# Decoder layer: feed-forwards, windowed attention, state-space mixer and memory attention

A Trainium2 kernel in Tile, and a series of changes to it. Each change is traced through the code, then its result is given.

The kernel runs three chunks of 352 tokens through a feed-forward, a mixer that joins block attention with a state-space path, attention over a memory, and a second feed-forward. `stage` brings a weight in by DMA, `loadw` splits it into a rounded `F32R` part and a remainder, and `mm3` sums three matmul passes over these halves in a PSUM bank. `rstd` sums squares over partitions with matmuls against `ones`, finds the reciprocal root on Vector with `rsqrt`, and spreads it back over 128 partitions with matmuls against `ident`. Most large activations live in the slots `K(0)` to `K(3)` and in the `X` tiles; PSUM pools are released and reopened between phases. Tile derives the semaphores and slot waits from the accesses, while `at` and `later` only set the priority among ready instructions.

## The inputs

The reference program's inputs, by name, type and shape:

~~~text
x_prompt: float32 [1, 1024, 1024]
x_sample: float32 [8, 4, 1024]
state_ssm_re: float32 [8, 32, 64]
state_ssm_im: float32 [8, 32, 64]
cache_swa_k: float32 [8, 128, 2, 64]
cache_swa_v: float32 [8, 128, 2, 64]
cache_mem_k: float32 [8, 256, 4, 256]
cache_mem_v: float32 [8, 256, 4, 256]
mem_prompt: float32 [1, 256, 1024]
ffn1_pre_g: float32 [1024]
ffn1_w_gate: float32 [1024, 2816]
ffn1_w_up: float32 [1024, 2816]
ffn1_w_down: float32 [2816, 1024]
ffn1_post_g: float32 [1024]
mix_pre_g: float32 [1024]
w_in: float32 [1024, 1280]
ssm_a_re: float32 [32, 64]
ssm_a_im: float32 [32, 64]
ssm_log_step: float32 [32]
ssm_b_re: float32 [32, 64, 16]
ssm_b_im: float32 [32, 64, 16]
ssm_c_re: float32 [32, 16, 64]
ssm_c_im: float32 [32, 16, 64]
ssm_d: float32 [512]
ssm_w_glu: float32 [512, 512]
ssm_b_glu: float32 [512]
attn_sinks: float32 [8]
ssm_out_g: float32 [512]
attn_out_g: float32 [512]
w_out: float32 [1024, 1024]
mix_post_g: float32 [1024]
mem_norm_g: float32 [1024]
w_mem_q: float32 [1024, 1024]
w_mem_k: float32 [1024, 1024]
w_mem_v: float32 [1024, 1024]
w_mem_o: float32 [1024, 1024]
xa_pre_g: float32 [1024]
xa_post_g: float32 [1024]
ffn2_pre_g: float32 [1024]
ffn2_w_gate: float32 [1024, 2816]
ffn2_w_up: float32 [1024, 2816]
ffn2_w_down: float32 [2816, 1024]
ffn2_post_g: float32 [1024]
~~~

## The kernel

This version passes the check below. Parts that the changes do not touch are left out, as marked.

~~~python
import math
from contextlib import contextmanager
import concourse.bass as bass
import concourse.tile as tile
from concourse import mybir
F32 = mybir.dt.float32
F32R = mybir.dt.float32r
I32 = mybir.dt.int32
AF = mybir.ActivationFunctionType
ALU = mybir.AluOpType
AX = mybir.AxisListType
PSUM = bass.MemoryType.PSUM
NT = 352
NP = 1024
NTOK = 1056
NH = 22
EPS = 1e-6
ORDER = (2, 0, 1)
P_ATT, P_U, P_SSM, P_SWA, P_MEM, P_GLU = 10000, 20000, 0, 15000, 30000, 25000
MAGIC = 12582912.0
PASSES = ((0, 0), (0, 1), (1, 0))
G_FFN1_PRE, G_FFN1_POST, G_MIX_PRE, G_MIX_POST, G_XA_PRE, G_XA_POST, G_FFN2_PRE, G_FFN2_POST, G_MEM, G_CAT = range(10)
SP_W, SP_WS, SP_M, SP_C, SP_CS, SP_COS, SP_SIN, SP_N = 0, 64, 192, 320, 464, 592, 720, 848
def decoder_step(tc, a, o, dbg=None, upto=99):
    nc = tc.nc
    v, sc, gp, pe, sy = nc.vector, nc.scalar, nc.gpsimd, nc.tensor, nc.sync
    dbg = dbg or {}
    def pool(name, side):
        return tc.alloc_tile_pool(name=name, bufs=1, side=side, reuse_waits="tile")
    const = pool("const", "left")
    wp = pool("wp", "left")
    sm = pool("sm", "left")
    pbase = tc.alloc_tile_pool(name="pbase", bufs=1, space=PSUM)
    ps = [tc.alloc_tile_pool(name="psum", bufs=1, space=PSUM)]
    xp = [pool("x1", "left")]
    kp_ = pool("keep", "right")
    rp = [pool("f1", "right")]
    def X(t, shape=(128, 8, NT), dtype=F32R):
        return xp[0].tile(list(shape), dtype, name=f"X{t}", tag=f"X{t}", bufs=2)
    def R(tag, shape, bufs=1, dtype=F32, p=None):
        return (p or rp[0]).tile(list(shape), dtype, name=tag, tag=tag, bufs=bufs)
    def K(i):
        return kp_.tile([128, 2816], F32, name=f"K{i}", tag=f"K{i}", bufs=1)
    def K8(i):
        return K(i).rearrange("p (k n) -> p k n", n=NT)
    def Q(n=NT):
        return sm.tile([128, NT], F32, name="q", tag="q", bufs=3)[:, :n]
    def S(n=NT):
        return sm.tile([128, NT], F32, name="sq", tag="sq", bufs=2)[:, :n]
    def tiny(w=8, tag="ti", bufs=12):
        return sm.tile([128, 8], F32, name=tag, tag=tag, bufs=bufs)[:, :w]
    turn = [ps[0]] * 6
    def bank():
        turn.append(turn.pop(0))
        return turn[-1].tile([128, 512], F32, name="mm", tag="mm", bufs=turn.count(turn[-1]))
    def pbank():
        return pbase.tile([128, 512], F32, name="px", tag="px", bufs=2)
    def wbank(tag, bufs=1):
        return ps[0].tile([128, 512], F32, name=tag, tag=tag, bufs=bufs)
    def at(base):
        tc.cur_priority = base
    @contextmanager
    def later(n):
        here = tc.cur_priority
        tc.cur_priority = here + n
        yield
        tc.cur_priority = here
    def cload(p, name, shape):
        t = p.tile(shape, F32, name="c_" + name)
        sy.dma_start(t, a[name])
        return t
    def scratch(name, shape):
        return tc.dram_tile(shape, F32, name=name)
    def dump(name, t):
        if name in dbg:
            sy.dma_start(dbg[name], t)
    def stage(src, raw=None):
        if raw is None:
            raw = wp.tile([128, 1024], F32, name="raw", tag="raw", bufs=2)
        sy.dma_start(raw, src)
        return raw
    def loadw(src, raw=None):
        if raw is None:
            raw = stage(src)
        w = wp.tile([128, 2, 1024], F32R, name="w", tag="w", bufs=6)
        sc.activation(w[:, 0], raw, AF.Copy)
        gp.tensor_sub(w[:, 1], raw, w[:, 0].bitcast(F32))
        return w
    def mm3(p, w, col, x, k, first, last, n=NT):
        for i, (wa, xa) in enumerate(PASSES):
            pe.matmul(p, w[:, wa, col:col + 128], x[xa][:, k, :n],
                      start=first and i == 0, stop=last and i == 2)
    def sqsum(chunks, n=NT, eng=v):
        tot = sm.tile([128, NT], F32, name="tot", tag="tot", bufs=2)[:, :n]
        for i, c in enumerate(chunks):
            if i == 0:
                sc.activation(tot, c, AF.Square)
            else:
                q = S(n)
                sc.activation(q, c, AF.Square)
                eng.tensor_add(tot, tot, q)
        return tot
    def rsqrt(ms, y, t):
        v.tensor_scalar(y.bitcast(I32), ms.bitcast(I32), -0.5, float(0x5F1FFFF9), op0=ALU.mult, op1=ALU.add)
        v.scalar_tensor_tensor(t, y, -0.703952253, y, op0=ALU.mult, op1=ALU.mult)
        v.tensor_mul(t, t, ms)
        v.scalar_tensor_tensor(y, t, 0.703952253 * 2.38924456, y, op0=ALU.add, op1=ALU.mult)
        v.tensor_mul(t, y, y)
        v.tensor_mul(t, t, ms)
        v.tensor_scalar(ms, t, 0.375, -1.25, op0=ALU.mult, op1=ALU.add)
        v.tensor_mul(t, t, ms)
        v.scalar_tensor_tensor(y, t, 1.875, y, op0=ALU.add, op1=ALU.mult)
    def rstd(tot, n=NT, factor=1.0, tag="y", bufs=2, lag=0, cols=None, p=None):
        nb = -(-n // 128)
        w = -(-n // nb)
        starts = [min(m * w, n - w) for m in range(nb)]
        p = pbank() if p is None else p
        with later(lag):
            for m, j in enumerate(starts):
                pe.matmul(p[:w, m:m + 1], tot[:, j:j + w], ones, start=True, stop=True)
        ms, r, t = tiny(nb), tiny(nb) if cols is None else cols, tiny(nb)
        v.tensor_scalar(ms[:w], p[:w, 0:nb], factor, EPS, op0=ALU.mult, op1=ALU.add)
        rsqrt(ms[:w], r[:w], t[:w])
        with later(lag // 2):
            for m, j in enumerate(starts):
                pe.matmul(p[:, 8 + j:8 + j + w], r[:w, m:m + 1].to_broadcast([w, 128]), ident[:w, :w],
                          start=True, stop=True)
        y = sm.tile([128, NT], F32, name=tag, tag=tag, bufs=bufs)[:, :n]
        sc.activation(y, p[:, 8:8 + n], AF.Copy)
        return y
    def split(x, hi, lo, lo_eng):
        sc.activation(hi, x, AF.Copy)
        lo_eng.tensor_sub(lo, x, hi.bitcast(F32))
    def gain(i, k):
        return gains[:, i * 8 + k:i * 8 + k + 1]
    def normed(x, gi, rs, hi, lo):
        t = Q()
        v.scalar_tensor_tensor(t, x, gi, rs, op0=ALU.mult, op1=ALU.mult)
        split(t, hi, lo, gp)
    def halves(t, h, gi):
        hi, lo = X(t), X(t)
        for k in range(8):
            sc.activation(hi[:, k], h[:, k], AF.Copy, scale=gain(gi, k))
            v.scalar_tensor_tensor(lo[:, k], h[:, k], gain(gi, k), hi[:, k].bitcast(F32),
                                   op0=ALU.mult, op1=ALU.subtract)
        return hi, lo
    def pre_rstd(h, lag=0, eng=v):
        return rstd(sqsum([h[:, k] for k in range(8)], eng=eng), tag="rs", bufs=3, lag=lag)
    def prenorm(t, h, gi):
        return halves(t, h, gi) + (pre_rstd(h),)
    def postnorm(y, gi, resid, alone=False):
        rs = rstd(sqsum([y[:, k] for k in range(8)]))
        for k in range(8):
            v.scalar_tensor_tensor(y[:, k], y[:, k], gain(gi, k), rs, op0=ALU.mult, op1=ALU.mult)
            (v if alone and k % 3 == 2 else gp).tensor_add(y[:, k], resid(k), y[:, k])
    def ffn(xn, wg, wu, wd, order, home, finish, filler, ready=None):
        acc = {}
        def gate_up(w, t, h, j):
            pg, pu = bank(), bank()
            for p, ww in ((pg, w[0]), (pu, w[1])):
                for k in range(8):
                    mm3(p[:, :NT], ww, k * 128, xn[t], k, k == 0, k == 7)
            s, u = R("sg", [128, NT], 2), Q()
            v.tensor_mul(s, pg[:, :NT], xn[t][2])
            sc.activation(s, s, AF.Silu)
            v.tensor_mul(u, pu[:, :NT], xn[t][2])
            v.tensor_mul(s, s, u)
            split(s, h[:, j, 0], h[:, j, 1], v)
        def down(w, t, h, first):
            if first:
                acc[t] = K8(home[t])
            for cs in (range(4), range(4, 8)):
                p = {c: bank() for c in cs}
                for j in range(2):
                    for c in cs:
                        for i, (wa, xa) in enumerate(PASSES):
                            pe.matmul(p[c][:, :NT], w[j][:, wa, c * 128:c * 128 + 128], h[:, j, xa],
                                      start=j == 0 and i == 0, stop=j == 1 and i == 2)
                for c in cs:
                    if first:
                        sc.activation(acc[t][:, c], p[c][:, :NT], AF.Copy)
                    else:
                        v.tensor_add(acc[t][:, c], acc[t][:, c], p[c][:, :NT])
        for g in range(NH // 2):
            if g == 0 and ready:
                ws, ds = ready
            else:
                ws = [(loadw(wg[2 * g + j]), loadw(wu[2 * g + j])) for j in range(2)]
                ds = [loadw(wd[2 * g + j]) for j in range(2)]
            hid = {}
            def gu(t):
                hid[t] = R("hid", [128, 2, 2, NT], 3, F32R)
                for j in range(2):
                    gate_up(ws[j], t, hid[t], j)
                    filler()
            last = g == NH // 2 - 1
            for n in (0, 1, 3, 4, 2, 5) if last else (0, 1, 3, 2, 4, 5):
                what, t = "down" if n > 2 else "gu", order[n % 3]
                if what == "gu":
                    gu(t)
                else:
                    down(ds, t, hid[t], g == 0)
                    if last:
                        finish(t, acc[t])
                    else:
                        filler()
    gains = cload(const, "gains", [128, 88])
    raws = [stage(a["wg1"][0])]
    def load_x(i, src):
        x = K8(i)
        for k in range(0, 8, 2):
            sy.dma_start(x[:, k:k + 2], src[:, k:k + 2])
        return x
    xr = {ORDER[0]: load_x(ORDER[0], a["xT"][ORDER[0]])}
    k3 = K(3)
    raws += [stage(a["wu1"][0])] + [stage(a[n][1], k3[:, 1024 * i:1024 * i + 1024]) for i, n in enumerate(("wg1", "wu1"))]
    ident = cload(const, "ident", [128, 128])
    ones = const.tile([128, 1], F32, name="ones")
    v.memset(ones, 1.0 / 1024)
    rho = const.tile([128, 32], F32, name="rho")
    for gi in (G_FFN1_POST, G_FFN2_POST):
        v.tensor_scalar(gains[:, gi * 8:gi * 8 + 8], gains[:, gi * 8:gi * 8 + 8], 0.5, None, op0=ALU.mult)
    spp = [scratch(f"sp{g}", [128, 2, SP_N]) for g in range(16)]
    spd = [spp[g // 2][:, g % 2] for g in range(32)]
    rd = scratch("rd", [128, 256])
    hd = [[scratch(f"h{i}_{t}", [128, 8, NT]) for t in range(3)] for i in range(3)]
    def memory_kv():
        def half():
            return wp.tile([128, 2, 1024], F32R, name="w", tag="w", bufs=6).rearrange(
                "p a (b n) -> p (a b) n", n=256)
        hi, lo = half(), half()
        tot = sm.tile([128, NT], F32, name="tot", tag="tot", bufs=2)[:, :256]
        for f in range(2):
            raw = wp.tile([128, 1024], F32, name="raw", tag="raw", bufs=2).rearrange("p (k n) -> p k n", n=256)
            sy.dma_start(raw, a["memT"][:, 4 * f:4 * f + 4])
            for i in range(4):
                k = 4 * f + i
                sc.activation(hi[:, k], raw[:, i], AF.Copy, scale=gain(G_MEM, k))
                v.scalar_tensor_tensor(lo[:, k], raw[:, i], gain(G_MEM, k), hi[:, k].bitcast(F32),
                                       op0=ALU.mult, op1=ALU.subtract)
                q = tot if k == 0 else S(256)
                sc.activation(q, raw[:, i], AF.Square)
                if k:
                    v.tensor_add(tot, tot, q)
        x = (hi, lo)
        rc = const.tile([128, 2], F32, name="rc")
        rs = rstd(tot, 256, cols=rc)
        for c in range(8):
            w = loadw(a["w_mem_k"][c])
            p = pbank()
            for k in range(8):
# ... lines 252 to 269 left out
    def ssm_prep():
        B = K(3)
        pos = [0]
        def take(n):
            r = B[:, pos[0]:pos[0] + n]
            pos[0] += n
            assert pos[0] <= 2816
            return r
        def tt(out, x, y, op=ALU.mult):
            v.tensor_tensor(out, x, y, op)
        def stt(out, x, s, y, op0, op1):
            v.scalar_tensor_tensor(out, x, s, y, op0=op0, op1=op1)
        def ts(out, x, s1, s2=None, op0=ALU.mult, op1=None):
            if s2 is None:
                v.tensor_scalar(out, x, s1, None, op0=op0)
            else:
                v.tensor_scalar(out, x, s1, s2, op0=op0, op1=op1)
# ... lines 287 to 289 left out
        LR = lre.rearrange("p (g j) -> p g j", j=9)
        LI = lim.rearrange("p (g j) -> p g j", j=9)
        tbc, tbs = take(224), take(224)
        TBC = tbc.rearrange("p (k g) -> p k g", g=32)
        TBS = tbs.rearrange("p (k g) -> p k g", g=32)
# ... lines 295 to 310 left out
        def phase1():
# ... lines 312 to 330 left out
            S_ = [(-1) ** i / math.factorial(2 * i + 1) for i in range(8)][::-1]
            C_ = [(-1) ** i / math.factorial(2 * i) for i in range(9)][::-1]
# ... lines 333 to 395 left out
            R = s0[:, :256].rearrange("p (g b) -> p g b", b=8)
            Q = s0[:, 256:].rearrange("p (g b) -> p g b", b=8)
# ... lines 398 to 402 left out
        def tables(q):
            pos[0] = base
            C = take(512).rearrange("p (g c) -> p g c", c=128)
            Z = take(512).rearrange("p (g c) -> p g c", c=128)
# ... lines 407 to 423 left out
        def groups(q):
            pos[0] = base
            bc = take(256)
            sy.dma_start(bc, a["ssm_bc"][q])
            B1, B2, C1, C2 = (bc[:, 64 * i:64 * i + 64].rearrange("p (g h) -> p g h", h=16) for i in range(4))
            bb, bb2, t64 = (take(64).rearrange("p (g h) -> p g h", h=16) for _ in range(3))
            gs = slice(4 * q, 4 * q + 4)
            cr = cre[:, gs][:, :, None].to_broadcast([128, 4, 16])
            ci = cim[:, gs][:, :, None].to_broadcast([128, 4, 16])
            ts(B2, B2, s1)
            ts(C1, C1, s1)
            ts(C2, C2, -1.0)
            tt(bb, B1, cr)
            tt(t64, B2, ci)
            tt(bb, bb, t64, ALU.subtract)
            tt(bb2, B2, cr)
            tt(t64, B1, ci)
            tt(bb2, bb2, t64, ALU.add)
            wt, out = take(128), take(528)
            w8, cx = out[:, 0:256], out[:, 256:528]
            clx, cls = cx[:, 0:144], cx[:, 144:272]
            t1, t2 = take(144), take(144)
            def j3(x, n=9):
                return x.rearrange("p (j h) -> p j h", h=16)[:, :n]
            for i in range(4):
                g = 4 * q + i
                def hb(x, n):
                    return x[:, i][:, None, :].to_broadcast([128, n, 16])
                def jb(x, j0, n):
                    return x[:, g, j0:j0 + n][:, :, None].to_broadcast([128, n, 16])
                tt(j3(t1), hb(C1, 9), jb(LR, 0, 9))
                tt(j3(t2), hb(C2, 9), jb(LI, 0, 9))
                tt(clx, t1, t2, ALU.add)
                tt(j3(t1, 8), hb(C2, 8), jb(LR, 1, 8))
                tt(j3(t2, 8), hb(C1, 8), jb(LI, 1, 8))
                tt(cls, t1[:, :128], t2[:, :128], ALU.subtract)
                tt(j3(t1, 8), hb(bb, 8), jb(LR, 0, 8))
                tt(j3(t2, 8), hb(bb2, 8), jb(LI, 0, 8))
                tt(wt, t1[:, :128], t2[:, :128], ALU.subtract)
                yield
                p = pbank()
                pe.transpose(p[:, 0:128], wt, ident)
                sc.activation(w8[:, 0:128], p[:, 0:128], AF.Copy)
                sc.activation(w8[:, 128:192], p[:, 0:64], AF.Copy, scale=-1.0)
                kp = sm.tile([128, 256], F32, name="kp", tag="tot", bufs=2)
                gp.memset(kp[:16, 0:128], 0.0)
                p = pbank()
                pe.matmul(p[:16, 0:128], bb[:, i], clx[:, 0:128], start=True, stop=True)
                sc.activation(kp[:16, 128:256], p[:16, 0:128], AF.Copy)
                kd = scratch(f"kp{g}", [16, 256])
                sc.dma_start(kd, kp[:16])
                src = bass.AP(tensor=kd.tensor, offset=kd.offset + 16, ap=[[16, 8], [256, 16], [1, 128]])
                sc.dma_start(spd[g][:, SP_M:SP_M + 128], src)
                sc.dma_start(spd[g][:, SP_W:SP_W + 192], w8[:, 0:192])
                sc.dma_start(spd[g][:, SP_C:SP_C + 272], cx)
                yield
        for _ in range(11):
            yield
        phase1()
        yield
        for q in range(8):
            tables(q)
            yield
            yield
            yield from groups(q)
    mid, marks = {}, {}
    def finish1(t, y):
        marks[t] = tc.cur_priority
        x = load_x(3, a["xT"][t])
        postnorm(y, G_FFN1_POST, lambda k: x[:, k])
        sc.dma_start(hd[0][t], y)
        mid[t] = prenorm(t, y, G_MIX_PRE)
    xn, ws, ds = {}, [], []
    pre = [loadw(None, raws[0])]
    for n, t in enumerate(ORDER):
        if n:
            xr[t] = load_x(t, a["xT"][t])
            xn[ORDER[n - 1]] += (pre_rstd(xr[ORDER[n - 1]]),)
        xn[t] = halves(t, xr[t], G_FFN1_PRE)
        if n == 0:
            pre += [loadw(None, r) for r in raws[1:]]
            ws = [pre[:2], pre[2:]]
        if n == 1:
            ds += [loadw(a["wd1"][0]), loadw(a["wd1"][1])]
    xn[1] += (pre_rstd(xr[1], eng=gp),)
    prep = ssm_prep()
    ffn(xn, a["wg1"], a["wu1"], a["wd1"], ORDER, (0, 1, 2), finish1, lambda: next(prep, None), (ws, ds))
    assert next(prep, 0) == 0
    for t in range(3):
        dump(f"mixn{t}", mid[t][0].bitcast(F32))
    held = []
    def end():
        for p in (rp[0], kp_, xp[0], ps[0], *held, pbase, sm, wp, const):
            p.release()
    if upto < 2:
        return end()
    rp[0].release()
    mp = rp[0] = pool("m1", "right")
    vT = mp.tile([128, NTOK + 128], F32, name="vT")
    mask = cload(mp, "mask", [128, 256])
    sinks = cload(mp, "sinks", [128, 9])
    qT = mp.tile([128, 4, NTOK], F32, name="qT")
    k2, k0 = K(2), K(0)
    kz = k2[:, :2 * NTOK].rearrange("p (g n) -> p g n", g=2)
    k1 = K(1)
    rts = [k[:, 2 * NTOK:].rearrange("p (i n) -> p i n", i=2) for k in (k2, k0, k1)]
    uT = [k0[:, :2 * NTOK].rearrange("p (i n) -> p i n", i=2)]
    def proj(w, t, p=None):
        p = bank() if p is None else p
        for k in range(8):
            mm3(p[:, :NT], w, k * 128, mid[t], k, k == 0, k == 7)
        return p[:, :NT]
    after = tc.cur_priority
    at(marks[1] - 30)
    wq = [loadw(a["w_in"][c]) for c in range(4, 10)]
    gp.memset(kz[64:128, 0, :], 0.0)
    gp.memset(kz[0:64, 1, :], 0.0)
    swap = list(range(8, 16)) + list(range(8)) + list(range(16, 32))
    def rope(x, s, rt):
        v.stream_shuffle(s, x, swap)
        gp.tensor_mul(s, s, rt[:, 1])
        v.tensor_mul(x, x, rt[:, 0])
    for t, rt in zip(ORDER, rts):
# ... lines 547 to 576 left out
    ps[0] = tc.alloc_tile_pool(name="psw", bufs=1, space=PSUM)
    base = tc.cur_priority
    at(base + P_ATT)
    def softmax_tail(sct, nh, mx, sk, width):
        nm, den, es = (tiny(8, "ta", 16) for _ in range(3))
        v.tensor_scalar(nm[:, :nh], mx[:, :nh], -1.0, None, op0=ALU.mult)
        for h in range(nh):
            sc.activation(sct[:, h], sct[:, h], AF.Exp, bias=nm[:, h:h + 1], scale=1.0, accum_out=den[:, h:h + 1])
        v.tensor_add(es[:, :nh], sk, nm[:, :nh])
        sc.activation(es[:, :nh], es[:, :nh], AF.Exp)
        v.tensor_add(den[:, :nh], den[:, :nh], es[:, :nh])
        v.reciprocal(den[:, :nh], den[:, :nh])
        for h in range(nh):
            v.tensor_scalar(sct[:, h], sct[:, h], den[:, h:h + 1], None, op0=ALU.mult)
    for b in range(9):
# ... lines 592 to 595 left out
        sc.activation(vT[:n, at_:at_ + 128], p[:n, 0:128], AF.Copy)
    def scores(b, half):
        k0, w = (b - 1) * 128, 256
        if b == 0:
# ... lines 600 to 602 left out
        mx = tiny(4, "ta", 16)
        qs = slice(b * 128, b * 128 + 128)
        for i in range(2):
            c = 2 * half + i
            p = wbank("ac", 2)
            pp = p[:, :2 * w].rearrange("p (g s) -> p g s", g=2)
            pe.matmul(pp, qT[:, c, qs], kz[:, :, k0:k0 + w], start=True, stop=True)
            for g in range(2):
                h = 2 * c + g
                v.tensor_tensor_reduce(out=st[:, 2 * i + g], in0=pp[:, g], in1=mask[:, 256 - w:256], scale=0.125,
                                       scalar=sinks[:, h:h + 1], op0=ALU.add, op1=ALU.max,
                                       accum_out=mx[:, 2 * i + g:2 * i + g + 1])
        softmax_tail(st, 4, mx, sinks[:, 4 * half:4 * half + 4], w)
        return b, half, st, k0, w, qs
    def combine(b, half, st, k0, w, qs):
        po = wbank("po")
        nb = w // 128
        for kb in range(nb):
            p = wbank("ac", 2)
            for g in range(2):
                for i in range(2):
                    pe.transpose(p[:, g * 256 + i * 128:g * 256 + i * 128 + 128],
                                 st[:, 2 * i + g, kb * 128:kb * 128 + 128], ident)
            pts.append(pts.pop(0))
            pt = pts[-1]
            (sc.activation(pt, p, AF.Copy) if kb else v.tensor_copy(pt, p))
            blk = k0 // 128 + kb
            for g in range(2):
                pe.matmul(po[64 * g:64 * g + 64, :256], vT[:, blk * 128 + 64 * g:blk * 128 + 64 * g + 64],
                          pt[:, g * 256:g * 256 + 256], start=kb == 0, stop=kb == nb - 1, tile_position=(0, 64 * g))
        sc.activation(qT[:, 2 * half:2 * half + 2, qs], po[:, :256].rearrange("p (c q) -> p c q", c=2), AF.Copy)
    def attend(blocks):
        held = None
        for b in blocks:
            for half in range(2):
                now = scores(b, half)
                if held:
                    combine(*held)
                held = now
        combine(*held)
    attend((5, 6, 7))
    mark = tc.cur_priority
    at(base + P_U)
    wu = [loadw(a["w_in"][c]) for c in range(4)]
    for t in ORDER:
        for c in range(4):
            v.tensor_mul(uT[c // 2][:, c % 2, t * NT:(t + 1) * NT], proj(wu[c], t, pbank()), mid[t][2])
    for i in range(2):
        dump(f"u{i}", uT[i])
    xp[0].release()
    sp_ = xp[0] = pool("s1", "left")
    def L(tag, shape, bufs=1):
        return sp_.tile(list(shape), F32, name=tag, tag=tag, bufs=bufs)
    s0, s4 = L("s0", [128, 256]), L("s4", [128, 256])
    sy.dma_start(s0, a["s0"][:, 0:256])
    sy.dma_start(s4, rd)
    def ssm():
        s4g = s4.rearrange("p (g b) -> p g b", b=8)
        perm = cload(sp_, "perm", [128, 128])
        us = L("us", [128, 8, 8, 16])
        gp.memset(us[:8, :, 4:8, :], 0.0)
        U, YT, YS = {}, {}, {}
        def gather(j):
            u = uT[j // 2][:, j % 2]
            ut = L("ut", [128, 8, 8, 16])
            for q in range(2):
                p = wbank("su")
                for i in range(4):
                    tau = 7 - (4 * q + i)
                    pe.transpose(p[:, i * 128:i * 128 + 128], u[:, tau:NP:8], ident)
                sc.activation(ut[:, :, 4 * q:4 * q + 4, :].rearrange("p g i h -> p i g h"),
                              p.rearrange("p (i g h) -> p i g h", i=4, h=16), AF.Copy)
            ug = U[j] = L("ug", [128, 8, 136], 2)
            for q in range(2):
                p = wbank("su")
                for i in range(4):
                    pe.transpose(p[:, i * 128:i * 128 + 128],
                                 ut[:, 4 * q + i].rearrange("p i h -> p (i h)"), ident)
                sc.activation(ug[:, 4 * q:4 * q + 4, 0:128], p.rearrange("p (g c) -> p g c", g=4), AF.Copy)
            p = wbank("su")
            for t in range(4):
                pe.transpose(p[:8, (3 - t) * 128:(3 - t) * 128 + 128], u[:, NP + t:NTOK:4], ident)
            sc.activation(us[:8, :, 0:4, :].rearrange("p g i h -> p i g h"),
                          p[:8].rearrange("p (i g h) -> p i g h", i=4, h=16), AF.Copy)
            p = wbank("su")
            for g in range(8):
                pe.transpose(p[:, g * 8:g * 8 + 8], us[:8, g].rearrange("p i h -> p (i h)"), ident[:8, :8])
            v.tensor_copy(ug[:, :, 128:136], p[:, :64].rearrange("p (g b) -> p g b", b=8))
        def advance(j, pr):
            ug, g0 = U[j], 8 * j + 2 * pr
            sp = L("sp", [128, 2, SP_N], 3)
            sy.dma_start(sp, spp[g0 // 2])
            p = wbank("sab")
            A = p[:, 0:256].rearrange("p (i c) -> p i c", c=128)
            Bq = p[:, 256:512].rearrange("p (i c) -> p i c", c=128)
            x, y, z = (L(n, [128, 2, 128]) for n in ("zx", "zy", "z"))
            zz = [L(f"zz{i}", [128, 2, 129], 2) for i in range(2)]
            for i in range(2):
                u = ug[:, 2 * pr + i, 0:128]
                pe.matmul(A[:, i], sp[:, i, SP_W:SP_W + 128], u, start=True, stop=True)
                pe.matmul(Bq[:, i], sp[:, i, SP_WS:SP_WS + 128], u, start=True, stop=True)
            v.tensor_mul(x, A, sp[:, :, SP_COS:SP_COS + 128])
            v.tensor_mul(y, Bq, sp[:, :, SP_SIN:SP_SIN + 128])
            v.tensor_add(x, x, y)
            for i in range(2):
                v.tensor_tensor_scan(z[:, i], rho[:, g0 + i:g0 + i + 1].to_broadcast([128, 128]), x[:, i],
                                     0.0, op0=ALU.mult, op1=ALU.add)
            for q, f in zip(zz, (SP_COS, SP_SIN)):
                v.memset(q[:, :, 0], 0.0)
                v.tensor_mul(q[:, :, 1:129], z, sp[:, :, f:f + 128])
            return j, pr, sp, zz
        def emit(j, pr, sp, zz):
            ug, g0 = U[j], 8 * j + 2 * pr
            if pr == 0:
                YT[j] = L("yt", [128, 8, 8, 16])
                YS[j] = L("ys", [8, 4, 8, 16])
            py = wbank("sy")
            for i in range(2):
                g = g0 + i
                ub = ug[:, 2 * pr + i, 128:136]
                pe.matmul(py[:, 384 + 8 * i:392 + 8 * i], sp[:, i, SP_W:SP_W + 128], ub, start=True, stop=True)
                ys = py[:8, 256 + 64 * i:320 + 64 * i]
                pe.matmul(ys, ub, sp[:, i, SP_M + 64:SP_M + 128], start=True, stop=False)
                pe.matmul(ys, s0[:, g * 8:g * 8 + 8], sp[:, i, SP_C + 16:SP_C + 80], start=False, stop=True)
                Y = py[:, i * 128:i * 128 + 128]
                pe.matmul(Y, ug[:, 2 * pr + i, 0:128], sp[:, i, SP_M:SP_M + 128], start=True, stop=False)
                pe.matmul(Y, zz[0][:, i, 0:128], sp[:, i, SP_C + 16:SP_C + 144], start=False, stop=False)
                pe.matmul(Y, zz[1][:, i, 0:128], sp[:, i, SP_CS:SP_CS + 128], start=False, stop=True)
            gs = slice(2 * pr, 2 * pr + 2)
            sc.activation(YT[j][:, :, gs, :].rearrange("p t g h -> p g t h"),
                          py[:, :256].rearrange("p (g t h) -> p g t h", g=2, h=16), AF.Copy)
            sc.activation(YS[j][:, :, gs, :].rearrange("p t g h -> p g t h"),
                          py[:8, 256:384].rearrange("p (g t h) -> p g t h", g=2, h=16), AF.Copy)
            v.tensor_add(s4g[:, g0:g0 + 2], s4g[:, g0:g0 + 2], py[:, 384:400].rearrange("p (g b) -> p g b", b=8))
            for q in range(2):
                v.tensor_copy(fin[:, q, g0:g0 + 2], zz[q][:, :, 128])
        def spread(j):
            u = uT[j // 2][:, j % 2]
            d = gains[:, 80 + j:81 + j]
            for q in range(2):
                p = wbank("su")
                for i in range(4):
                    pe.transpose(p[:, i * 128:i * 128 + 128],
                                 YT[j][:, 4 * q + i].rearrange("p g h -> p (g h)"), ident)
                uu = u[:, 0:NP].rearrange("p (c t) -> p t c", t=8)[:, 4 * q:4 * q + 4]
                v.scalar_tensor_tensor(uu, uu, d, p.rearrange("p (t c) -> p t c", t=4), op0=ALU.mult, op1=ALU.add)
            p = wbank("su")
            for t in range(4):
                pe.transpose(p[:, t * 8:t * 8 + 8], YS[j][:, t].rearrange("p k h -> p (k h)"), ident[:8, :8])
            uu = u[:, NP:NTOK].rearrange("p (b t) -> p t b", t=4)
            v.scalar_tensor_tensor(uu, uu, d, p[:, :32].rearrange("p (t b) -> p t b", t=4), op0=ALU.mult, op1=ALU.add)
        pairs = [(j, pr) for j in range(4) for pr in range(4)]
        gather(0)
        held = advance(0, 0)
        for n, (j, pr) in enumerate(pairs):
            if pr == 2 and j < 3:
                gather(j + 1)
            now = advance(*pairs[n + 1]) if n < 15 else None
            emit(*held)
            held = now
            if pr == 3:
                spread(j)
                if j == 1:
                    sc.activation(uT[0], uT[0], AF.Gelu_apprx_tanh)
        p = wbank("su")
        pe.matmul(p[:, :32], ident, fin[:, 0], start=True, stop=False)
        pe.matmul(p[:, :32], perm, fin[:, 1], start=False, stop=True)
        fo = L("z", [128, 32])
        v.tensor_copy(fo, p[:, :32])
# ... lines 772 to 775 left out
    at(base + P_MEM)
    wgl = [loadw(a["w_glu"][i]) for i in range(2)]
    memory_kv()
    at(mark)
    kc, vc, smask = L("kc", [128, 8, 128]), L("vc", [128, 8, 128]), L("smask", [128, 2, 160])
    sy.dma_start(kc, a["swa_kT"])
    sy.dma_start(vc, a["swa_v"])
    sy.dma_start(smask, a["smask"])
    def swa_sample():
# ... lines 785 to 815 left out
        for b in range(8):
            f, r4 = b // 4, 32 * (b % 4)
            r = slice(r4, r4 + 32)
            pe.matmul(p[r, f * 128:f * 128 + 128], t1[:, f * 128 + r4:f * 128 + r4 + 32], vc[:, b],
                      start=True, stop=False, tile_position=(0, r4))
            pe.matmul(p[r, f * 128:f * 128 + 128], t2[:32, f * 128 + r4:f * 128 + r4 + 32], vT[:32, NTOK:NTOK + 128],
                      start=False, stop=True, tile_position=(0, r4))
        ot = L("t1", [128, 256])
        v.tensor_copy(ot, p[:, :256])
        p = wbank("ac", 2)
        for f in range(2):
            pe.transpose(p[:, f * 128:f * 128 + 128], ot[:, f * 128:f * 128 + 128], ident)
        for f in range(2):
            for g in range(2):
                r = slice(64 * g, 64 * g + 64)
                v.tensor_copy(
                    qT[r, :, NP + 16 * f:NP + 16 * f + 16].rearrange("p c (b t) -> p b c t", t=4),
                    p[r, f * 128:f * 128 + 128].rearrange("p (b e c t) -> p b e c t", b=4, e=2, c=4)[:, :, g])
    arms = {}
    def arm(t):
        arms[t] = rstd(sqsum([qT[:, c, t * NT:(t + 1) * NT] for c in range(4)]), factor=2.0, tag="rs", bufs=3,
                       p=wbank("ac", 2))
    swa_sample()
    arm(2)
    attend((0, 1, 2))
    arm(0)
    attend((3, 4))
    arm(1)
    dump("att", qT)
    sy.dma_start(o["skc"], a["swa_kn"])
    sy.dma_start(o["svc"], a["swa_vn"])
    at(base + P_GLU)
    ps[0].release()
    ps[0] = tc.alloc_tile_pool(name="psum2", bufs=1, space=PSUM)
    pmm = ps[0]
    held.append(pmm)
    ps[0] = tc.alloc_tile_pool(name="psg", bufs=1, space=PSUM)
    turn[:] = [pmm] * 2 + [ps[0]] * 4
    xp[0].release()
    xp[0] = pool("x2", "left")
    mixed, gl = {}, {}
    def cat(t, f):
        cols = slice(t * NT, (t + 1) * NT)
        return [qT[:, c, cols] for c in range(4)] if f else [uT[j // 2][:, j % 2, cols] for j in range(4)]
    def cat_norm(t, f, rs):
        for n, x in enumerate(cat(t, f)):
            k = 4 * f + n
            q = Q()
            v.scalar_tensor_tensor(q, x, gain(G_CAT, k), rs, op0=ALU.mult, op1=ALU.mult)
            split(q, mixed[t][0][:, k], mixed[t][1][:, k], v if n % 2 else gp)
    for t in ORDER:
        gl[t] = X(t)
        for i in range(2):
            g = uT[i][:, :, t * NT:(t + 1) * NT]
            if i:
                sc.activation(g, g, AF.Gelu_apprx_tanh)
            split(g, gl[t][:, 2 * i:2 * i + 2], gl[t][:, 4 + 2 * i:6 + 2 * i], gp if i else v)
    def glu(t):
        ch = cat(t, 0)
        for c in range(4):
            p = pbank()
            for k in range(4):
                for i, (wa, xa) in enumerate(PASSES):
                    o0 = ((c % 2) * 4 + k) * 128
                    pe.matmul(p[:, :NT], wgl[c // 2][:, wa, o0:o0 + 128], gl[t][:, 4 * xa + k],
                              start=k == 0 and i == 0, stop=k == 3 and i == 2)
            q = S()
            sc.activation(q, p[:, :NT], AF.Sigmoid, bias=gains[:, 84 + c:85 + c])
            (gp if c % 2 else v).tensor_mul(ch[c], ch[c], q)
        dump(f"ysm{t}", uT[0][:, :, t * NT:(t + 1) * NT])
        mixed[t] = (X(t), X(t))
        cat_norm(t, 1, arms[t])
        return rstd(sqsum(ch), factor=2.0, p=bank())
    prev = None
    for t in ORDER:
        rs = glu(t)
        if prev:
            cat_norm(*prev)
        prev = t, 0, rs
    cat_norm(*prev)
    rp[0].release()
    rp[0] = pool("m2", "right")
    ys = [2, 3]
    def project(src, xs, order, done, before=lambda t: None, filler=lambda: None, ks=range(8)):
        res = [loadw(src[c]) for c in range(4)]
        for t in order:
            before(t)
            ys.append(ys.pop(0))
            y = K8(ys[-1])
            for c in range(8):
                w = res[c] if c < 4 else loadw(src[c])
                p = bank()
                for k in ks:
                    mm3(p[:, :NT], w, k * 128, xs[t], k, k == ks[0], k == ks[-1])
                if len(xs[t]) == 3:
                    v.tensor_mul(y[:, c], p[:, :NT], xs[t][2])
                else:
                    sc.activation(y[:, c], p[:, :NT], AF.Copy)
                filler()
            done(t, y)
    def resid(src):
        def get(k):
            hcs.append(hcs.pop(0))
            x = hcs[-1]
            sy.dma_start(x, src[:, k])
            return x
        return get
    xa, cx, xn = {}, {}, {}
    def after_out(t, y):
        postnorm(y, G_MIX_POST, resid(hd[0][t]))
        sc.dma_start(hd[1][t], y)
        xa[t] = prenorm(t, y, G_XA_PRE)
# ... lines 928 to 935 left out
    ps[0] = tc.alloc_tile_pool(name="psx", bufs=1, space=PSUM)
# ... lines 937 to 979 left out
    def mem_sample(qx):
        hi, lo = cx[2]
        c0 = NP - 2 * NT
        def spread(src):
            z = R("qz", [128, 1056], 2)
            gp.memset(z, 0.0)
            for h in range(4):
                v.tensor_copy(z[:, h * 256:h * 256 + 288].rearrange("p (b x) -> p b x", x=36)[:, :, 0:4],
                              src[:, h].rearrange("p (b t) -> p b t", t=4))
            return z[:, 0:1024].rearrange("p (h b c) -> p h b c", h=4, c=32)
        def sweep(p, src, z):
            for d in range(2):
                for b in range(8):
                    m = R("kv", [128, 4, 256], 2)
                    sy.dma_start(m, src[b, d])
                    for h in range(4):
                        pe.matmul(p[32 * h:32 * h + 32, 0:256], z[d][:, h, b], m[:, h],
                                  start=d == 0 and b == 0, stop=d == 1 and b == 7, tile_position=(0, 32 * h))
                    yield
# ... lines 999 to 1026 left out
    def step():
        for g in sample:
            next(g, None)
    def after_q(t, y):
        cx[t] = (X(t), X(t))
        if t == 2:
            sample.append(mem_sample(y))
            step()
        mem_prompt(t, y)
    project(a["w_mem_q"], xa, ORDER, after_q, filler=step)
    def drain(t):
        while t == 2 and next(sample[0], 0) is None:
            pass
    def after_o(t, y):
        postnorm(y, G_XA_POST, resid(hd[1][t]))
        sc.dma_start(hd[2][t], y)
        xn[t] = prenorm(t, y, G_FFN2_PRE)
    project(a["w_mem_o"], cx, (0, 1, 2), after_o, drain, step)
    ps[0].release()
    ps[0] = tc.alloc_tile_pool(name="psf", bufs=1, space=PSUM)
# ... lines 1047 to 1049 left out
    def finish2(t, y):
        x = load_x(2, hd[2][t])
        postnorm(y, G_FFN2_POST, lambda k: x[:, k], t == 2)
        for k in range(0, 8, 2):
            sc.dma_start(o["yT"][t, :, k:k + 2], y[:, k:k + 2])
    ffn(xn, a["wg2"], a["wu2"], a["wd2"], (0, 1, 2), (0, 1, 3), finish2, lambda: None)
    return end()
def _layout(i):
# ... lines 1058 to 1060 left out
    def wl(w, m=128):
        k, n = w.shape
        return c(w.reshape(k // 128, 128, n // m, m).transpose(2, 1, 0, 3).reshape(n // m, 128, k // 128 * m))
    def vec(x):
        return x.reshape(-1, 128).T
# ... lines 1066 to 1085 left out
    def rows2(re, im):
        return np.concatenate([re, im], 0)
# ... lines 1088 to 1102 left out
    pos = np.concatenate([np.arange(1024), np.tile(2048 + np.arange(4), 8)]).astype(f)
# ... lines 1104 to 1133 left out
_OUTS = {"yT": (3, 128, 8, NT), "p_state": (128, 32), "s_state": (128, 256), "pk": (128, 160), "pv": (128, 160),
# ... lines 1135 to 1141 left out
    def new(n):
        return r[n][:, 128:].T.reshape(8, 4, 2, 64)
# ... lines 1144 to 1151 left out
def kernel(**inputs):
    import numpy as np
    import concourse.bacc as bacc
    from concourse.bass_utils import run_bass_kernel_spmd
    arrays = _layout({n: np.asarray(x) for n, x in inputs.items()})
    nc = bacc.Bacc("TRN2", target_bir_lowering=False, num_devices=1)
    a = {n: nc.dram_tensor(n, x.shape, F32, kind="ExternalInput").ap() for n, x in arrays.items()}
    o = {n: nc.dram_tensor("o_" + n, s, F32, kind="ExternalOutput").ap() for n, s in _OUTS.items()}
    with tile.TileContext(nc, schedule_with_timeline_sim=True) as tc:
        decoder_step(tc, a, o)
    r = run_bass_kernel_spmd(nc, [{n: x for n, x in arrays.items()}], core_ids=[0]).results[0]
    return _unlay({n: r["o_" + n] for n in _OUTS})
~~~

## The check

Each version is built for the chip and then run in the instruction-level simulator with its race detector on. The run must end, and the outputs must be finite and agree with the reference within bounds. A version can fail by a data race (a PSUM bank conflict among them), a semaphore race, a deadlock, NaN or inf, wrong values, a read of memory that it has not written, or a refusal by the build. The simulator fills memory that was never written with NaN and refuses most reads of bytes that still belong to an earlier tile. Tile gives a tile its slot at its first write; tiles of one tag take their slots in the order in which the code first writes them, while other ready work may be reordered; a deadlock over slots is found when the kernel is built.

## Change 1, to the kernel above

~~~diff
--- before.py
+++ after.py
@@ -630,7 +630,8 @@
             for g in range(2):
                 pe.matmul(po[64 * g:64 * g + 64, :256], vT[:, blk * 128 + 64 * g:blk * 128 + 64 * g + 64],
                           pt[:, g * 256:g * 256 + 256], start=kb == 0, stop=kb == nb - 1, tile_position=(0, 64 * g))
-        sc.activation(qT[:, 2 * half:2 * half + 2, qs], po[:, :256].rearrange("p (c q) -> p c q", c=2), AF.Copy)
+        for i in range(2):
+            sc.activation(qT[:, 2 * half + i, qs], po[:, 128 * i:128 * i + 128], AF.Copy)
     def attend(blocks):
         held = None
         for b in blocks:
@@ -647,8 +648,6 @@
     for t in ORDER:
         for c in range(4):
             v.tensor_mul(uT[c // 2][:, c % 2, t * NT:(t + 1) * NT], proj(wu[c], t, pbank()), mid[t][2])
-    for i in range(2):
-        dump(f"u{i}", uT[i])
     xp[0].release()
     sp_ = xp[0] = pool("s1", "left")
     def L(tag, shape, bufs=1):
@@ -739,6 +738,11 @@
         def spread(j):
             u = uT[j // 2][:, j % 2]
             d = gains[:, 80 + j:81 + j]
+            p = wbank("su")
+            for t in range(4):
+                pe.transpose(p[:, t * 8:t * 8 + 8], YS[j][:, t].rearrange("p k h -> p (k h)"), ident[:8, :8])
+            uu = u[:, NP:NTOK].rearrange("p (b t) -> p t b", t=4)
+            v.scalar_tensor_tensor(uu, uu, d, p[:, :32].rearrange("p (t b) -> p t b", t=4), op0=ALU.mult, op1=ALU.add)
             for q in range(2):
                 p = wbank("su")
                 for i in range(4):
@@ -746,11 +750,6 @@
                                  YT[j][:, 4 * q + i].rearrange("p g h -> p (g h)"), ident)
                 uu = u[:, 0:NP].rearrange("p (c t) -> p t c", t=8)[:, 4 * q:4 * q + 4]
                 v.scalar_tensor_tensor(uu, uu, d, p.rearrange("p (t c) -> p t c", t=4), op0=ALU.mult, op1=ALU.add)
-            p = wbank("su")
-            for t in range(4):
-                pe.transpose(p[:, t * 8:t * 8 + 8], YS[j][:, t].rearrange("p k h -> p (k h)"), ident[:8, :8])
-            uu = u[:, NP:NTOK].rearrange("p (b t) -> p t b", t=4)
-            v.scalar_tensor_tensor(uu, uu, d, p[:, :32].rearrange("p (t b) -> p t b", t=4), op0=ALU.mult, op1=ALU.add)
         pairs = [(j, pr) for j in range(4) for pr in range(4)]
         gather(0)
         held = advance(0, 0)
~~~

The change splits the copy out of `po` at the end of `combine` into two copies, drops the `u0`/`u1` dumps, and moves the `YS` part of `spread` ahead of its `YT` part. Two things are to be checked: whether the reordered `su` banks are still written, read and released in an order that can finish, and whether the two copies fill the same `qT` elements from `po`.

`spread(j)` takes three tiles of tag `su`, which has one slot. Each is filled by `pe.transpose` from `YS[j]` or `YT[j]` and drained by one `v.scalar_tensor_tensor`, and the next tile's first write waits for that drain. The drain needs only the bank, `gains` and `u`, so no holder of the slot waits for a later `su` tile. `YS[j]` and `YT[j]` are complete, because `spread(j)` stands after the fourth `emit`. The `YS` part updates columns 1024 to 1055 of `u` and the `YT` part columns 0 to 1023, so their order changes no value.

In `combine`, the single copy viewed 256 columns of `po` as `(c q)` with `c=2`. Index i of `c` is `po[:, 128 * i:128 * i + 128]` and went to `qT[:, 2 * half + i, qs]`, which is what each new copy names. Both copies stand after the last matmul into `po`, and the one `po` slot is released after both. The removed dumps emitted nothing, since `kernel` passes no `dbg`.

Verdict: it passes the check.

Result: the version passed the check.

## Change 2, to the kernel above

~~~diff
--- before.py
+++ after.py
@@ -17,6 +17,7 @@
 EPS = 1e-6
 ORDER = (2, 0, 1)
 P_ATT, P_U, P_SSM, P_SWA, P_MEM, P_GLU = 10000, 20000, 0, 15000, 30000, 25000
+LAG = (0, 0, 0, 54, 54, 0, 50)
 MAGIC = 12582912.0
 PASSES = ((0, 0), (0, 1), (1, 0))
 G_FFN1_PRE, G_FFN1_POST, G_MIX_PRE, G_MIX_POST, G_XA_PRE, G_XA_POST, G_FFN2_PRE, G_FFN2_POST, G_MEM, G_CAT = range(10)
@@ -74,14 +75,9 @@
     def dump(name, t):
         if name in dbg:
             sy.dma_start(dbg[name], t)
-    def stage(src, raw=None):
-        if raw is None:
-            raw = wp.tile([128, 1024], F32, name="raw", tag="raw", bufs=2)
+    def loadw(src):
+        raw = wp.tile([128, 1024], F32, name="raw", tag="raw", bufs=2)
         sy.dma_start(raw, src)
-        return raw
-    def loadw(src, raw=None):
-        if raw is None:
-            raw = stage(src)
         w = wp.tile([128, 2, 1024], F32R, name="w", tag="w", bufs=6)
         sc.activation(w[:, 0], raw, AF.Copy)
         gp.tensor_sub(w[:, 1], raw, w[:, 0].bitcast(F32))
@@ -113,17 +109,17 @@
     def rstd(tot, n=NT, factor=1.0, tag="y", bufs=2, lag=0, cols=None, p=None):
         nb = -(-n // 128)
         w = -(-n // nb)
-        starts = [min(m * w, n - w) for m in range(nb)]
+        ws = [min(w, n - m * w) for m in range(nb)]
         p = pbank() if p is None else p
         with later(lag):
-            for m, j in enumerate(starts):
-                pe.matmul(p[:w, m:m + 1], tot[:, j:j + w], ones, start=True, stop=True)
+            for m, b in enumerate(ws):
+                pe.matmul(p[:b, m:m + 1], tot[:, m * w:m * w + b], ones[:, 0:1], start=True, stop=True)
         ms, r, t = tiny(nb), tiny(nb) if cols is None else cols, tiny(nb)
         v.tensor_scalar(ms[:w], p[:w, 0:nb], factor, EPS, op0=ALU.mult, op1=ALU.add)
         rsqrt(ms[:w], r[:w], t[:w])
         with later(lag // 2):
-            for m, j in enumerate(starts):
-                pe.matmul(p[:, 8 + j:8 + j + w], r[:w, m:m + 1].to_broadcast([w, 128]), ident[:w, :w],
+            for m, b in enumerate(ws):
+                pe.matmul(p[:, 8 + m * w:8 + m * w + b], r[:b, m:m + 1].to_broadcast([b, 128]), ident[:b, :b],
                           start=True, stop=True)
         y = sm.tile([128, NT], F32, name=tag, tag=tag, bufs=bufs)[:, :n]
         sc.activation(y, p[:, 8:8 + n], AF.Copy)
@@ -204,17 +200,8 @@
                         finish(t, acc[t])
                     else:
                         filler()
+    ident = cload(const, "ident", [128, 128])
     gains = cload(const, "gains", [128, 88])
-    raws = [stage(a["wg1"][0])]
-    def load_x(i, src):
-        x = K8(i)
-        for k in range(0, 8, 2):
-            sy.dma_start(x[:, k:k + 2], src[:, k:k + 2])
-        return x
-    xr = {ORDER[0]: load_x(ORDER[0], a["xT"][ORDER[0]])}
-    k3 = K(3)
-    raws += [stage(a["wu1"][0])] + [stage(a[n][1], k3[:, 1024 * i:1024 * i + 1024]) for i, n in enumerate(("wg1", "wu1"))]
-    ident = cload(const, "ident", [128, 128])
     ones = const.tile([128, 1], F32, name="ones")
     v.memset(ones, 1.0 / 1024)
     rho = const.tile([128, 32], F32, name="rho")
@@ -487,33 +474,44 @@
             yield
             yield from groups(q)
     mid, marks = {}, {}
+    def load_x(i, src):
+        x = K8(i)
+        for k in range(0, 8, 2):
+            sy.dma_start(x[:, k:k + 2], src[:, k:k + 2])
+        return x
     def finish1(t, y):
         marks[t] = tc.cur_priority
         x = load_x(3, a["xT"][t])
         postnorm(y, G_FFN1_POST, lambda k: x[:, k])
         sc.dma_start(hd[0][t], y)
         mid[t] = prenorm(t, y, G_MIX_PRE)
-    xn, ws, ds = {}, [], []
-    pre = [loadw(None, raws[0])]
+    xn, xr, ws, ds = {}, {}, [], []
+    def load_pair(j):
+        ws.append((loadw(a["wg1"][j]), loadw(a["wu1"][j])))
     for n, t in enumerate(ORDER):
+        if n == 0:
+            g0 = loadw(a["wg1"][0])
+        xr[t] = load_x(t, a["xT"][t])
         if n:
-            xr[t] = load_x(t, a["xT"][t])
-            xn[ORDER[n - 1]] += (pre_rstd(xr[ORDER[n - 1]]),)
-        xn[t] = halves(t, xr[t], G_FFN1_PRE)
+            u = ORDER[n - 1]
+            with later(LAG[n-1]):
+                xn[u] += (pre_rstd(xr[u], LAG[n+2], v),)
+        with later(LAG[5] if n==2 else 0):
+            xn[t] = halves(t, xr[t], G_FFN1_PRE)
         if n == 0:
-            pre += [loadw(None, r) for r in raws[1:]]
-            ws = [pre[:2], pre[2:]]
+            ws.append((g0, loadw(a["wu1"][0])))
+            load_pair(1)
         if n == 1:
             ds += [loadw(a["wd1"][0]), loadw(a["wd1"][1])]
-    xn[1] += (pre_rstd(xr[1], eng=gp),)
+    with later(LAG[2]):
+        xn[1] += (pre_rstd(xr[1], LAG[6], gp),)
     prep = ssm_prep()
     ffn(xn, a["wg1"], a["wu1"], a["wd1"], ORDER, (0, 1, 2), finish1, lambda: next(prep, None), (ws, ds))
     assert next(prep, 0) == 0
     for t in range(3):
         dump(f"mixn{t}", mid[t][0].bitcast(F32))
-    held = []
     def end():
-        for p in (rp[0], kp_, xp[0], ps[0], *held, pbase, sm, wp, const):
+        for p in (rp[0], kp_, xp[0], ps[0], pmm, pbase, sm, wp, const):
             p.release()
     if upto < 2:
         return end()
@@ -842,13 +840,13 @@
     attend((3, 4))
     arm(1)
     dump("att", qT)
-    sy.dma_start(o["skc"], a["swa_kn"])
-    sy.dma_start(o["svc"], a["swa_vn"])
+    for i in range(8):
+        sc.dma_start(o["skc"][i], a["swa_kn"][i])
+        sc.dma_start(o["svc"][i], a["swa_vn"][i])
     at(base + P_GLU)
     ps[0].release()
     ps[0] = tc.alloc_tile_pool(name="psum2", bufs=1, space=PSUM)
     pmm = ps[0]
-    held.append(pmm)
     ps[0] = tc.alloc_tile_pool(name="psg", bufs=1, space=PSUM)
     turn[:] = [pmm] * 2 + [ps[0]] * 4
     xp[0].release()
~~~

The change makes the last block in `rstd` shorter instead of overlapping, drops early weight staging, adds `LAG` priorities, splits the cache output DMAs, and names `pmm` in `end`. Two things are to be checked: whether the start-up tiles under `LAG` get their slots without a circular wait, and whether every element of `p[:w, 0:nb]` that `tensor_scalar` reads has been written.

The start-up code makes six `w` tiles: `g0`, the first `wu1`, the second pair and two of `wd1`. Tag `w` has six slots, and the next `loadw` comes in group 1 of `ffn`. `LAG` delays only the matmuls inside `rstd`. These need `tot`, `ones`, `ident` and the small tiles of the same call, never a later tile, so the third `tot` and the third `px` tile can take the first one's slot. No circle closes there.

In `rstd`, n = 352 gives nb = 3 and w = 118, so `ws` is [118, 118, 116]. The first loop writes `p[:b, m:m + 1]`, which in column 2 covers rows 0 to 115. The `v.tensor_scalar` then reads `p[:w, 0:nb]`: 3 × 118 = 354 elements, of which 352 have a writer. Rows 116 and 117 of column 2 have none, and the first `pre_rstd` uses a fresh `px` bank. A chip would not be harmed, since the broadcast takes only `r[:b, m:m + 1]` with b = 116, but the simulator refuses the read.

Verdict: it reads memory that it has not written, or goes out of bounds.

Result: the version read memory that it had not written, or went out of bounds.

~~~text
RuntimeError: Attempt to read data for psum tensor px_187 (id: 1) accessed memory that's partially uninitialized
~~~

## Change 3, to the kernel above

~~~diff
--- before.py
+++ after.py
@@ -17,6 +17,7 @@
 EPS = 1e-6
 ORDER = (2, 0, 1)
 P_ATT, P_U, P_SSM, P_SWA, P_MEM, P_GLU = 10000, 20000, 0, 15000, 30000, 25000
+LAG = (0, 0, 0, 54, 54, 0, 50)
 MAGIC = 12582912.0
 PASSES = ((0, 0), (0, 1), (1, 0))
 G_FFN1_PRE, G_FFN1_POST, G_MIX_PRE, G_MIX_POST, G_XA_PRE, G_XA_POST, G_FFN2_PRE, G_FFN2_POST, G_MEM, G_CAT = range(10)
@@ -74,14 +75,9 @@
     def dump(name, t):
         if name in dbg:
             sy.dma_start(dbg[name], t)
-    def stage(src, raw=None):
-        if raw is None:
-            raw = wp.tile([128, 1024], F32, name="raw", tag="raw", bufs=2)
+    def loadw(src):
+        raw = wp.tile([128, 1024], F32, name="raw", tag="raw", bufs=2)
         sy.dma_start(raw, src)
-        return raw
-    def loadw(src, raw=None):
-        if raw is None:
-            raw = stage(src)
         w = wp.tile([128, 2, 1024], F32R, name="w", tag="w", bufs=6)
         sc.activation(w[:, 0], raw, AF.Copy)
         gp.tensor_sub(w[:, 1], raw, w[:, 0].bitcast(F32))
@@ -204,17 +200,8 @@
                         finish(t, acc[t])
                     else:
                         filler()
+    ident = cload(const, "ident", [128, 128])
     gains = cload(const, "gains", [128, 88])
-    raws = [stage(a["wg1"][0])]
-    def load_x(i, src):
-        x = K8(i)
-        for k in range(0, 8, 2):
-            sy.dma_start(x[:, k:k + 2], src[:, k:k + 2])
-        return x
-    xr = {ORDER[0]: load_x(ORDER[0], a["xT"][ORDER[0]])}
-    k3 = K(3)
-    raws += [stage(a["wu1"][0])] + [stage(a[n][1], k3[:, 1024 * i:1024 * i + 1024]) for i, n in enumerate(("wg1", "wu1"))]
-    ident = cload(const, "ident", [128, 128])
     ones = const.tile([128, 1], F32, name="ones")
     v.memset(ones, 1.0 / 1024)
     rho = const.tile([128, 32], F32, name="rho")
@@ -487,33 +474,44 @@
             yield
             yield from groups(q)
     mid, marks = {}, {}
+    def load_x(i, src):
+        x = K8(i)
+        for k in range(0, 8, 2):
+            sy.dma_start(x[:, k:k + 2], src[:, k:k + 2])
+        return x
     def finish1(t, y):
         marks[t] = tc.cur_priority
         x = load_x(3, a["xT"][t])
         postnorm(y, G_FFN1_POST, lambda k: x[:, k])
         sc.dma_start(hd[0][t], y)
         mid[t] = prenorm(t, y, G_MIX_PRE)
-    xn, ws, ds = {}, [], []
-    pre = [loadw(None, raws[0])]
+    xn, xr, ws, ds = {}, {}, [], []
+    def load_pair(j):
+        ws.append((loadw(a["wg1"][j]), loadw(a["wu1"][j])))
     for n, t in enumerate(ORDER):
+        if n == 0:
+            g0 = loadw(a["wg1"][0])
+        xr[t] = load_x(t, a["xT"][t])
         if n:
-            xr[t] = load_x(t, a["xT"][t])
-            xn[ORDER[n - 1]] += (pre_rstd(xr[ORDER[n - 1]]),)
-        xn[t] = halves(t, xr[t], G_FFN1_PRE)
+            u = ORDER[n - 1]
+            with later(LAG[n-1]):
+                xn[u] += (pre_rstd(xr[u], LAG[n+2], v),)
+        with later(LAG[5] if n==2 else 0):
+            xn[t] = halves(t, xr[t], G_FFN1_PRE)
         if n == 0:
-            pre += [loadw(None, r) for r in raws[1:]]
-            ws = [pre[:2], pre[2:]]
+            ws.append((g0, loadw(a["wu1"][0])))
+            load_pair(1)
         if n == 1:
             ds += [loadw(a["wd1"][0]), loadw(a["wd1"][1])]
-    xn[1] += (pre_rstd(xr[1], eng=gp),)
+    with later(LAG[2]):
+        xn[1] += (pre_rstd(xr[1], LAG[6], gp),)
     prep = ssm_prep()
     ffn(xn, a["wg1"], a["wu1"], a["wd1"], ORDER, (0, 1, 2), finish1, lambda: next(prep, None), (ws, ds))
     assert next(prep, 0) == 0
     for t in range(3):
         dump(f"mixn{t}", mid[t][0].bitcast(F32))
-    held = []
     def end():
-        for p in (rp[0], kp_, xp[0], ps[0], *held, pbase, sm, wp, const):
+        for p in (rp[0], kp_, xp[0], ps[0], pmm, pbase, sm, wp, const):
             p.release()
     if upto < 2:
         return end()
@@ -842,13 +840,13 @@
     attend((3, 4))
     arm(1)
     dump("att", qT)
-    sy.dma_start(o["skc"], a["swa_kn"])
-    sy.dma_start(o["svc"], a["swa_vn"])
+    for i in range(8):
+        sc.dma_start(o["skc"][i], a["swa_kn"][i])
+        sc.dma_start(o["svc"][i], a["swa_vn"][i])
     at(base + P_GLU)
     ps[0].release()
     ps[0] = tc.alloc_tile_pool(name="psum2", bufs=1, space=PSUM)
     pmm = ps[0]
-    held.append(pmm)
     ps[0] = tc.alloc_tile_pool(name="psg", bufs=1, space=PSUM)
     turn[:] = [pmm] * 2 + [ps[0]] * 4
     xp[0].release()
~~~

The change drops early weight staging through `K(3)`, reorders the start-up loads, adds `LAG` priorities, splits the cache output DMAs into eight on the scalar queue, and names `pmm` in `end`. Two things are to be checked: whether the `raw`, `w`, `tot` and `px` slots are freed in an order the lagged work permits, and whether `end` releases every open pool, `pmm` included, in a valid order.

Start-up makes six `w` tiles for six slots, and the seventh `loadw` comes in group 1 of `ffn`. Each `raw` is freed by its own `sc.activation` and `gp.tensor_sub`. Three `rstd` calls share two `tot` and two `px` slots, so the third waits for the first. The first call's matmuls are delayed by 54 and 27, but a delay ranks ready work and adds no dependency. They need `tot`, `ones`, `ident` and the small tiles of the same call, and the copy that drains the bank takes one of three `rs` slots. The `gate_up` matmuls can fill the six `mm` banks and stall on `xn[t][2]`, yet the lagged matmuls need no `mm` bank and go through.

For `end`, `held` receives one element in the printed lines, `pmm`, so the new tuple lists the same pools in the same order. PSUM closes as `ps[0]`, `pmm`, `pbase`, the left side as `xp[0]`, `sm`, `wp`, `const`, the right side as `rp[0]`, `kp_`: each the reverse of opening. `pmm` is bound before the last `return end()`, and `upto` is 99. The split cache copies run from DRAM to DRAM and hold no slot. Their `range(8)` matches the eight samples that `kc` and `vc` hold, though the shape of `skc` stands in a part left out.

Verdict: it passes the check.

Result: the version passed the check.

## Change 4, to the kernel above

~~~diff
--- before.py
+++ after.py
@@ -112,18 +112,18 @@
         v.scalar_tensor_tensor(y, t, 1.875, y, op0=ALU.add, op1=ALU.mult)
     def rstd(tot, n=NT, factor=1.0, tag="y", bufs=2, lag=0, cols=None, p=None):
         nb = -(-n // 128)
-        w = -(-n // nb)
-        starts = [min(m * w, n - w) for m in range(nb)]
+        nb += n % nb != 0
+        w = n // nb
         p = pbank() if p is None else p
         with later(lag):
-            for m, j in enumerate(starts):
-                pe.matmul(p[:w, m:m + 1], tot[:, j:j + w], ones, start=True, stop=True)
+            for m in range(nb):
+                pe.matmul(p[:w, m:m + 1], tot[:, m * w:m * w + w], ones[:, 0:1], start=True, stop=True)
         ms, r, t = tiny(nb), tiny(nb) if cols is None else cols, tiny(nb)
         v.tensor_scalar(ms[:w], p[:w, 0:nb], factor, EPS, op0=ALU.mult, op1=ALU.add)
         rsqrt(ms[:w], r[:w], t[:w])
         with later(lag // 2):
-            for m, j in enumerate(starts):
-                pe.matmul(p[:, 8 + j:8 + j + w], r[:w, m:m + 1].to_broadcast([w, 128]), ident[:w, :w],
+            for m in range(nb):
+                pe.matmul(p[:, 8 + m * w:8 + m * w + w], r[:w, m:m + 1].to_broadcast([w, 128]), ident[:w, :w],
                           start=True, stop=True)
         y = sm.tile([128, NT], F32, name=tag, tag=tag, bufs=bufs)[:, :n]
         sc.activation(y, p[:, 8:8 + n], AF.Copy)
~~~

The change replaces the overlapping column blocks in `rstd` with equal blocks, adding one block when `nb` does not divide `n`. Two things are to be checked: whether `nb * w` equals `n` for every width passed, so that `p[:, 8:8 + n]` is fully written, and whether the `nb` columns fit `tiny`, `rc` and the part of `p` below column 8.

The printed calls of `rstd` pass 352 columns, the default `NT`, or 256 from `memory_kv`. For 352, `nb` starts at 3; 352 % 3 is 1, so `nb` becomes 4 and `w` is 88, and 4 × 88 = 352. For 256, `nb` is 2 with no remainder and `w` is 128, and 2 × 128 = 256. The second loop therefore writes columns 8 to 359, or 8 to 263, once each with no gap. That is exactly what `sc.activation(y, p[:, 8:8 + n], AF.Copy)` reads, and column 359 is inside a bank of 512.

The first loop writes rows 0 to `w` - 1 of columns 0 to `nb` - 1, so each element of `p[:w, 0:nb]` has a writer. Four columns stay below column 8, where the broadcast begins, and fit the eight columns of a `tiny` tile. `rc` has two columns and is used with `nb` = 2. Each matmul is its own group with `start=True`, which clears status bits and leaves data, so neighbouring columns keep their sums.

Verdict: it passes the check.

Result: the version passed the check.

## Change 5, on top of change 3

~~~diff
--- before.py
+++ after.py
@@ -109,17 +109,17 @@
     def rstd(tot, n=NT, factor=1.0, tag="y", bufs=2, lag=0, cols=None, p=None):
         nb = -(-n // 128)
         w = -(-n // nb)
-        starts = [min(m * w, n - w) for m in range(nb)]
+        ws = [min(w, n - m * w) for m in range(nb)]
         p = pbank() if p is None else p
         with later(lag):
-            for m, j in enumerate(starts):
-                pe.matmul(p[:w, m:m + 1], tot[:, j:j + w], ones, start=True, stop=True)
+            for m, b in enumerate(ws):
+                pe.matmul(p[:b, m:m + 1], tot[:, m * w:m * w + b], ones[:, 0:1], start=True, stop=True)
         ms, r, t = tiny(nb), tiny(nb) if cols is None else cols, tiny(nb)
         v.tensor_scalar(ms[:w], p[:w, 0:nb], factor, EPS, op0=ALU.mult, op1=ALU.add)
         rsqrt(ms[:w], r[:w], t[:w])
         with later(lag // 2):
-            for m, j in enumerate(starts):
-                pe.matmul(p[:, 8 + j:8 + j + w], r[:w, m:m + 1].to_broadcast([w, 128]), ident[:w, :w],
+            for m, b in enumerate(ws):
+                pe.matmul(p[:, 8 + m * w:8 + m * w + b], r[:b, m:m + 1].to_broadcast([b, 128]), ident[:b, :b],
                           start=True, stop=True)
         y = sm.tile([128, NT], F32, name=tag, tag=tag, bufs=bufs)[:, :n]
         sc.activation(y, p[:, 8:8 + n], AF.Copy)
@@ -202,8 +202,10 @@
                         filler()
     ident = cload(const, "ident", [128, 128])
     gains = cload(const, "gains", [128, 88])
-    ones = const.tile([128, 1], F32, name="ones")
+    ones = const.tile([128, 128], F32, name="ones")
     v.memset(ones, 1.0 / 1024)
+    unit = const.tile([128, 128], F32, name="unit")
+    v.memset(unit, 1.0)
     rho = const.tile([128, 32], F32, name="rho")
     for gi in (G_FFN1_POST, G_FFN2_POST):
         v.tensor_scalar(gains[:, gi * 8:gi * 8 + 8], gains[:, gi * 8:gi * 8 + 8], 0.5, None, op0=ALU.mult)
~~~

The change gives `rstd` a shorter last block in place of overlapping blocks, widens `ones` to 128 columns, and adds a `unit` tile of ones. Two things are to be checked: whether all rows of `p[:w, 0:nb]` read by `tensor_scalar` were written by the matmuls before it, and whether the larger `const` pool still fits beside the other SBUF pools.

In the first loop of `rstd` the row count is now `b`, taken from `ws`, while `v.tensor_scalar` still reads `p[:w, 0:nb]`. With n = 352, `nb` is 3, `w` is 118 and `ws` is [118, 118, 116]. Columns 0 and 1 are written on rows 0 to 117, column 2 on rows 0 to 115. The read covers rows 0 to 117 of all three, so rows 116 and 117 of column 2 have no writer. The first call, `pre_rstd(xr[u], LAG[n+2], v)` for chunk 2, takes the first `px` bank, into which no other code has written.

`ones` grows from 4 to 512 bytes per partition and `unit` adds 512, so the tiles of `const` grow by 1,020 bytes before padding. The printed `raw`, `w`, `q`, `sq`, `tot`, `y`, `rs`, `X`, `K`, `sg` and `hid` slots of the first feed-forward come to 206,592 of the roughly 212,992 usable bytes, and the printed `tiny` and `const` tiles add under 3,000, so the printed tiles of that phase fit. The read in `rstd` is what breaks. On a chip those two rows would be harmless, since the broadcast uses only `r[:b, m:m + 1]`; the simulator refuses them.

Verdict: it reads memory that it has not written, or goes out of bounds.

Result: the version read memory that it had not written, or went out of bounds.

~~~text
RuntimeError: Attempt to read data for psum tensor px_189 (id: 1) accessed memory that's partially uninitialized
~~~
